# A change to a kernel

A Trainium2 kernel in raw Bass. Each change is traced through the code before it is run; then its result is given, and at the end why.

## The inputs

From the reference program:

~~~python
D_MODEL = 1024
BATCH = 1
SEQ = 256
DEPTH = 2
GRID_W = 64
CTX_LEN = 256
HEAD_DIM = 64
A_Q_HEADS = 8
A_KV_HEADS = 2
B_Q_HEADS = 8
B_KV_HEADS = 2
C_HEADS = 16
Q_BLOCK = 128
WINDOW = 128
NA_ROWS = 8
NA_COLS = 16
ROPE_THETA = 10000.0
D_FF = 2816
N_EXPERTS = 8
TOP_K = 2
D_FF_EXPERT = 3584
N_MOD = 6
EPS = 1e-6
NEG_INF = -1e30
ATTN_SCALE = HEAD_DIM ** -0.5
kernel_name = 'hybrid_dit_prefix_block'
_drawn_inputs = setup_inputs
def setup_inputs(seed: int = 0) -> dict:
    key = jax.random.key(seed)
    keys = iter(jax.random.split(key, 64))
    ne, no = (DEPTH + 1) // 2, DEPTH // 2
    in_even = (A_Q_HEADS + 2 * A_KV_HEADS + B_Q_HEADS + 2 * B_KV_HEADS) * HEAD_DIM
    mix_even = (A_Q_HEADS + B_Q_HEADS) * HEAD_DIM
    mix_odd = C_HEADS * HEAD_DIM
    def normal(shape, scale):
        return scale * jax.random.normal(next(keys), shape, jnp.float32)
    def gain(shape):
        return 1.0 + normal(shape, 0.05)
    return {
        'x': normal((BATCH, SEQ, D_MODEL), 1.0),
        'c': normal((BATCH, D_MODEL), 1.0),
        'ctx': normal((BATCH, CTX_LEN, D_MODEL), 1.0),
        'c_ctx': normal((D_MODEL,), 1.0),
        'e_w_mod': normal((ne, D_MODEL, N_MOD * D_MODEL), D_MODEL ** -0.5),
        'e_b_mod': normal((ne, N_MOD * D_MODEL), 0.02),
        'e_g_pre_mix': gain((ne, D_MODEL)),
        'e_g_post_mix': gain((ne, D_MODEL)),
        'e_g_pre_ffn': gain((ne, D_MODEL)),
        'e_g_post_ffn': gain((ne, D_MODEL)),
        'e_w_in': normal((ne, D_MODEL, in_even), D_MODEL ** -0.5),
        'e_w_out': normal((ne, mix_even, D_MODEL), mix_even ** -0.5),
        'e_g_q': gain((ne, HEAD_DIM)),
        'e_g_k': gain((ne, HEAD_DIM)),
        'e_sink': normal((ne, B_Q_HEADS), 0.5),
        'e_w_gate': normal((ne, D_MODEL, D_FF), D_MODEL ** -0.5),
        'e_w_up': normal((ne, D_MODEL, D_FF), D_MODEL ** -0.5),
        'e_w_down': normal((ne, D_FF, D_MODEL), D_FF ** -0.5),
        'o_w_mod': normal((no, D_MODEL, N_MOD * D_MODEL), D_MODEL ** -0.5),
        'o_b_mod': normal((no, N_MOD * D_MODEL), 0.02),
        'o_g_pre_mix': gain((no, D_MODEL)),
        'o_g_post_mix': gain((no, D_MODEL)),
        'o_g_pre_ffn': gain((no, D_MODEL)),
        'o_g_post_ffn': gain((no, D_MODEL)),
        'o_w_in': normal((no, D_MODEL, 3 * mix_odd), D_MODEL ** -0.5),
        'o_w_out': normal((no, mix_odd, D_MODEL), mix_odd ** -0.5),
        'o_rpb': normal((no, C_HEADS, 2 * NA_ROWS - 1, 2 * NA_COLS - 1), 0.1),
        'o_w_router': normal((no, D_MODEL, N_EXPERTS), D_MODEL ** -0.5),
        'o_w_gate': normal((no, N_EXPERTS, D_MODEL, D_FF_EXPERT), D_MODEL ** -0.5),
        'o_w_up': normal((no, N_EXPERTS, D_MODEL, D_FF_EXPERT), D_MODEL ** -0.5),
        'o_w_down': normal((no, N_EXPERTS, D_FF_EXPERT, D_MODEL), D_FF_EXPERT ** -0.5),
    }
def setup_inputs(seed=0):
    import zlib
    import numpy as np
    out = dict(_drawn_inputs(seed))
    spreads = {}
    factors = {'e_g_q': 8.0, 'e_g_k': 4.078, 'e_sink': 8.0, 'o_g_post_ffn': 2.94, 'o_rpb': 3.788}
    for name, (base, spread) in spreads.items():
        noise = np.random.default_rng([zlib.crc32(name.encode()), seed]).standard_normal(out[name].shape)
        drawn = base * np.exp(spread * noise) if base else spread * noise
        out[name] = __import__('jax').numpy.asarray(drawn.astype(out[name].dtype))
    for name, factor in factors.items():
        out[name] = (out[name] * factor).astype(out[name].dtype)
    return out
~~~

## The kernel

This version passes the check below. Parts that the changes do not touch are left out, as marked.

~~~python
from contextlib import ExitStack
import concourse.bass as bass
from concourse import mybir
import numpy as np
P = 128
D = 1024
KD = D // P
SEQ = 256
CTX = 256
TILES = (SEQ + CTX) // P
LAT_TILES = SEQ // P
GRID_W = 64
ROWS = SEQ // GRID_W
# ... lines 14 to 17 left out
EXPERTS = 8
QKV_E = 1536
GROUP_E = QKV_E // 2
QK_E = 10 * DH
HEADS_O = 16
# ... lines 23 to 26 left out
ROW_SHIFTS = 2 * ROWS - 1
# ... lines 28 to 35 left out
N = 512
SLOT = 4 * N
RAW = 6
SPLIT = 3
FFC = 256
# ... lines 41 to 43 left out
ITEM_COLS = 12
EVEN_BANKS = [(0, 1, 4, 5), (2, 3, 6, 7)]
ODD_BANKS = [(0, 1, 2, 7), (0, 1, 2, 7), (3, 4, 5, 6), (0, 1, 2, 7), (3, 4, 5, 6), (0, 1, 2, 7)]
# ... lines 47 to 63 left out
C_COL = C_ROPE + 4 * 32
C_IOTA = C_COL + GRID_W
C_TRI = C_IOTA + P
C_E8 = C_TRI + P
C_SEL = C_E8 + EXPERTS
C_ALL = C_SEL + 2
def shape_constants():
# ... lines 71 to 78 left out
    for t in range(2):
        token = t * P + i
        row, col = (token // GRID_W).astype(np.float32), (token % GRID_W).astype(np.float32)
# ... lines 82 to 95 left out
class Chain:
    def __init__(self, eng, sem):
        self.eng, self.sem, self.n = eng, sem, 0
    def add(self, ins):
        ins.then_inc(self.sem, 1)
        self.n = self.n + 1
    def wait(self):
        self.eng.wait_ge(self.sem, self.n)
def build(nc, a):
    with ExitStack() as ctx:
        def sem(name):
            return ctx.enter_context(nc.semaphore(name))
        def sems(prefix, names):
            return {n: sem(f"{prefix}_{n}") for n in names.split()}
        def sb(name, shape, dt=F32, scope=ctx):
            return scope.enter_context(nc.sbuf_tensor(name, shape, dt))
# ... lines 112 to 114 left out
        rpb_sb = sb("rpb_sb", [HEADS_O * ROW_SHIFTS, P])
        x_lat = sb("x_lat", [P, LAT_TILES, D])
        hh = sb("hh", [P, KD, N], F32R)
        hl = sb("hl", [P, KD, N], F32R)
        o_sb = sb("o_sb", [P, D])
        const = sb("const", [P, C_ALL])
        vt = sb("vt", [P, 2, 80])
        silu_c = sb("silu_c", [P, KD, 2])
        mod = sb("mod", [P, 2, N_MOD * KD, 2])
        coef_a = sb("coef_a", [P, 2, 2, KD, 2])
        coef_g = sb("coef_g", [P, 2, 2, KD, 2])
        qk_gain = sb("qk_gain", [P, 2, DH])
        sink = sb("sink", [P, 8])
# ... lines 128 to 134 stand in the diff
        neg_max = sb("neg_max", [P, 2, 8])
        sink_arg = sb("sink_arg", [P, 2, 8])
        sink_exp = sb("sink_exp", [P, 2, 8])
        exp_sum = sb("exp_sum", [P, 2, 8])
        exp_inv = sb("exp_inv", [P, 2, 8])
        with ExitStack() as even:
            x_ctx = sb("x_ctx", [P, 2, D], F32, even)
# ... lines 142 to 144 left out
            with ExitStack() as s:
                qkv = sb("qkv", [P, TILES, QKV_E], F32, s)
# ... lines 147 to 156 left out
        with ExitStack() as s:
# ... lines 158 to 160 left out
            o_bias = sb("o_bias", [P, 4, SEQ], F32, s)
            o_p = sb("o_p", [P, 2, 2, N], F32, s)
            o_pt = sb("o_pt", [P, 2, 2, N], F32, s)
        with ExitStack() as s:
            m_gate = sb("m_gate", [P, 1, D], F32, s)
            m_tmp = sb("m_tmp", [P, 2, D], F32, s)
            m_mod = sb("m_mod", [P, 2, KD, P], F32, s)
            m_acc = sb("m_acc", [P, 2, D], F32, s)
            h_hi = sb("h_hi", [P, 2, D], F32R, s)
            h_lo = sb("h_lo", [P, 2, D], F32R, s)
            m_silu = sb("m_silu", [P, 1, FFC], F32, s)
# ... lines 172 to 175 left out
            pick = sb("pick", [P, 2, P], F32R, s)
# ... lines 177 to 184 left out
            items = sb("items", [P, 7, ITEM_COLS], F32, s)
# ... lines 186 to 188 left out
            table = sb("table", [1, 16], I32, s)
        ps = ctx.enter_context(nc.psum_tensor("ps", [P, 8, N], F32))
        bias_dram = nc.dram_tensor("bias_scratch", [HEADS_O * ROW_SHIFTS, GRID_W, P], F32, kind="Internal").ap()
# ... lines 192 to 200 left out
        mods = sems("mod", "bc_hi bc_lo row turned taken")
        act_chain, dve_chain = sem("act_chain"), sem("dve_chain")
        st = sems("set", "vt silu_c vec coef0 coef1 pool")
        norms = [sems(f"norm{i}", "root xn xt t1 hi lo") for i in range(5)]
        router = sems("router", "logits back exp ex sel rank")
        gates = [sems(f"gate{i}", "bc sb") for i in range(5)]
        resids = [sems(f"resid{i}", "root x") for i in range(5)]
        gemms = [sems(f"gemm{i}", "act dve") for i in range(2)]
        ffns = [sems(f"ffn{i}", "silu h t hi lo") for i in range(3)]
        attns = [sems(f"attn{i}", "s nm p t pta ptd o osb ot oth otl") for i in range(2)]
        qk = sems("qk", "ssq root ready t act dve")
        bias = sems("bias", "rows wrote pool")
        bias_landed = [sem(f"bias_landed{i}") for i in range(4)]
        route_ready, pick_ready, gathered, ht_hi, ht_lo = (sem(n) for n in
# ... lines 215 to 217 left out
        acc_added = [sem(f"acc_added{t}") for t in range(2)]
        out_stored = sem("out_stored")
        def used(s, turns=0):
            return slot_used, turns * RAW + s + 1
        even_plan = {"groups": 2 * TILES, "even": True}
        odd_plan = {"groups": 4, "even": False}
        qkv_p = [[qkv[:, b, i * GROUP_E:i * GROUP_E + N] for i in range(2)] for b in range(2)]
        qkv_pt = [[qkv[:, 2 + b, i * GROUP_E:i * GROUP_E + N] for i in range(2)] for b in range(2)]
        def qkv_parts(n, t):
            src = ps[:, EVEN_BANKS[n % 2][t], :]
# ... lines 228 to 231 left out
            if n == 1:
                return [(qkv[:, t, N:GROUP_E], src[:, 0:256]),
                        (queries[1][:, 0], src[:, 256:512].rearrange("p (c d) -> p c d", d=DH))]
            return [(queries[1][:, 1], src[:, 0:256].rearrange("p (c d) -> p c d", d=DH)),
                    (qkv[:, t, GROUP_E + 8 * DH:QKV_E], src[:, 256:512])]
        def nkeys(plan, g):
            return N if not plan["even"] or g // 2 < LAT_TILES else CTX
        def has_sink(plan, g):
            return plan["even"] and g % 2 == 1
# ... lines 241 to 244 left out
        def qk_root():
            return qk_t[:, 9, 64:104]
        def attention_mod(at):
            return MIX_MODS + QK_MODS + at // 2
# ... lines 249 to 255 stand in the diff
                    mod_copy(attention_mod(at) - 1, 7)
                if at < pairs:
                    g, n = at // 4, nkeys(plan, at // 4)
                    act.wait_ge(s["nm"], at + 1)
                    if at >= 2:
                        act.wait_ge(s["t"], at - 1)
                    for i in range(2):
                        h = 2 * (at % 4) + i
                        ins = act.activation(buf(p, at % 2, i)[:, 0:n], ps[:, 2 * (at % 2) + i, 0:n], ACT.Exp,
                                             bias=neg_max[:, g % 2, h:h + 1], accum_out=exp_sum[:, g % 2, h:h + 1])
                    if has_sink(plan, g):
# ... lines 267 to 272 stand in the diff
                    act.activation(buf(pt, (at - 1) % 2, 0)[:, 0:n], ps[:, 4, 0:n], ACT.Copy).then_inc(s["pta"], 1)
                for half in range(2):
                    t = turned_out(at, half, pairs)
                    if t is not None:
                        act.wait_ge(s["ot"], 2 * t + half + 1)
                        act.activation(hh[:, 4 * half:4 * half + 4, t * P:(t + 1) * P],
                                       ps[:, 7, :].rearrange("p (k n) -> p k n", n=P), ACT.Copy).then_inc(s["oth"], 1)
                if plan["even"] and at < pairs:
                    split_to(mod_slot(MIX_MODS + QK_MODS) + at + 2)
        block = ctx.enter_context(nc.Block())
        @block.sync
        def _(sp):
            sp.dma_start(const[:], a["constants"]).then_inc(const_loaded, 16)
            for layer, rows in (("e", vrow0), ("o", vrow1)):
                sp.dma_start(rows[0:48, :], a[f"{layer}_b_mod"].rearrange("o (r p) -> (o r) p", p=P)).then_inc(vec_loaded, 16)
                for i, g in enumerate(("pre_mix", "post_mix", "pre_ffn", "post_ffn")):
                    sp.dma_start(rows[48 + 8 * i:56 + 8 * i, :],
                                 a[f"{layer}_g_{g}"].rearrange("o (r p) -> (o r) p", p=P)).then_inc(vec_loaded, 16)
            sp.dma_start(vrow0[80:88, :], a["c"].rearrange("o (r p) -> (o r) p", p=P)).then_inc(vec_loaded, 16)
            sp.dma_start(vrow0[88:96, :], a["c_ctx"].rearrange("(r p) -> r p", p=P)).then_inc(vec_loaded, 16)
            sp.dma_start(x_lat[:], a["x"].rearrange("o (t p) d -> p (o t) d", p=P)).then_inc(x_loaded, 16)
            sp.dma_start(x_ctx[:], a["ctx"].rearrange("o (t p) d -> p (o t) d", p=P)).then_inc(x_loaded, 16)
            def fill(s, pairs, turns=0):
                before = s - RAW
                if before >= 0:
                    sp.wait_ge(lo_ready, turns * RAW + before + 1)
                for dst, src in pairs:
                    sp.dma_start(dst, src).then_inc(raw_landed[s % RAW], 16)
            def fill_projection(s, w, n, half):
                dst = raw[:, s % RAW, :].rearrange("p (k n) -> p k n", n=N)
                src = w.rearrange("o (k p) n -> p (o k) n", p=P)[:, 4 * half:4 * half + 4, n * N:(n + 1) * N]
# ... lines 304 to 313 left out
            def swiglu_stream(first, chunks, wg, wu, wd, expert_k, expert_b, item_turns):
                def gu(s, kk, turns, j):
                    for half in range(2):
                        dst = raw[:, (s + half) % RAW, :].rearrange("p (k n) -> p k n", n=N)
# ... lines 318 to 320 left out
                def down(s, kk, turns, j):
                    dst = raw[:, s % RAW, :].rearrange("p (b n) -> p b n", n=D)
# ... lines 323 to 348 left out
            with sp.Fori(0, EXPERTS - 1) as i:
                swiglu_stream(MOE_S, CHUNKS_O, og, ou, od, i * KD, i * (D_FFE // P), i * turns_per_item)
            sp.wait_ge(route_ready, 1)
            n_items = sp.value_load(table[0:1, ITEM_COLS:ITEM_COLS + 1], min_val=EXPERTS, max_val=EXPERTS + 3)
            with sp.Fori(EXPERTS - 1, n_items) as i:
                e = sp.value_load(table[0:1, bass.ds(i, 1)], min_val=0, max_val=EXPERTS - 1)
                swiglu_stream(MOE_S, CHUNKS_O, og, ou, od, e * KD, e * (D_FFE // P), i * turns_per_item)
# ... lines 356 to 364 stand in the diff
            pool.memset(eps[:], EPS).then_inc(st["pool"], 1)
            pool.memset(rpb_sb[:], 0.0).then_inc(st["pool"], 1)
            for i, name in enumerate(("e_g_q", "e_g_k")):
                pool.dma_start(qk_gain[:, i, :], bass.AP(a[name].tensor, 0, [[0, P], [1, DH]])).then_inc(misc_loaded, 16)
            pool.dma_start(sink[:], bass.AP(a["e_sink"].tensor, 0, [[0, P], [1, 8]])).then_inc(misc_loaded, 16)
            pool.dma_start(w_router[:], a["o_w_router"].rearrange("o (k p) e -> p (o k) e", p=P)).then_inc(misc_loaded, 16)
            pool.wait_ge(st["pool"], 3)
            for h in range(HEADS_O):
                r0 = NA_ROWS - ROWS
                pool.dma_start(rpb_sb[h * ROW_SHIFTS:(h + 1) * ROW_SHIFTS, GRID_W - NA_COLS:GRID_W - NA_COLS + RPB_W],
                               a["o_rpb"][0, h, r0:r0 + ROW_SHIFTS, :]).then_inc(bias["rows"], 16)
            pool.wait_ge(bias["rows"], 16 * HEADS_O)
            n_rows = HEADS_O * ROW_SHIFTS
            pool.dma_start(bass.AP(bias_dram.tensor, 0, [[GRID_W * P, n_rows], [P, GRID_W], [1, P]]),
                           bass.AP(rpb_sb, 0, [[P, n_rows], [0, GRID_W], [1, P]])).then_inc(bias["wrote"], 16)
            pool.wait_ge(bias["wrote"], 16)
            def mask_unit(u):
                pool.wait_ge(bias_landed[u % 4], 32 * (u // 4 + 1))
                v = o_bias[:, u % 4, :].rearrange("p (k c) -> p k c", c=GRID_W)
# ... lines 384 to 403 stand in the diff
            ahead = [0]
            def hi(s, turns=0):
                act.wait_ge(raw_landed[s % RAW], turns * 32 + 32 * (s // RAW + 1))
                if s >= SPLIT:
                    act.wait_ge(*used(s - SPLIT, turns))
                act.activation(whi[:, s % SPLIT, :], raw[:, s % RAW, :], ACT.Copy).then_inc(hi_ready, 1)
            def split_to(s):
# ... lines 411 to 416 left out
            def mod_copy(c, bank):
# ... lines 418 to 420 left out
                act.activation(mod_row[:, c % 2, :], ps[:, bank, :], ACT.Copy).then_inc(mods["row"], 1)
            def rms(src, col, signal):
                chain.wait()
                chain.add(act.activation(o_sb[:], src, ACT.Square, accum_out=ssq[:, col:col + 1]))
# ... lines 425 to 430 stand in the diff
                        act.wait_ge(x_ready[0], x_ready[1] + i - i0 + 1)
                    rms(x_tile(t), 4 + i, m["root"])
            def norm_hi(m, tiles, mod_tile, i0=0, dst=None):
                for i, t in enumerate(tiles, i0):
                    if dst is None:
                        act.wait_ge(m["t1"], i + 1)
                        act.activation(hh[:, :, t * P:(t + 1) * P], mod_tile[:, i % 2], ACT.Copy).then_inc(m["hi"], 1)
                    else:
                        act.wait_ge(router["back"], i + 1)
                        act.activation(dst[:, i, :], ps[:, 2 + 2 * i:4 + 2 * i, :].rearrange("p b n -> p (b n)"),
                                       ACT.Copy).then_inc(m["hi"], 1)
            def gate(g, dst, rows=(0,), banks=(6, 4)):
                for n, (j, bank) in enumerate(zip(rows, banks)):
                    act.wait_ge(g["bc"], n + 1)
                    act.activation(dst[:, j, :], bank_pair(bank), ACT.Copy).then_inc(g["sb"], 1)
# ... lines 446 to 449 left out
            def swiglu(f, first, m_tiles, silu, hth):
                def silu_chunk(kk, turns):
                    act.wait_ge(*used(first + (3 * kk if kk else 1), turns))
                    act.activation(silu[:], ps[:, 0:m_tiles, 0:FFC], ACT.Silu).then_inc(f["silu"], 1)
# ... lines 454 to 484 left out
            act.activation(silu_c[:], ps[:, 0, 80:96].rearrange("p (j k) -> p k j", j=2), ACT.Silu).then_inc(st["silu_c"], 1)
# ... lines 486 to 490 left out
            for c in range(MIX_MODS):
                split_to(mod_slot(c) + 3)
                mod_copy(c, c % 2)
                split_to(mod_slot(c) + 4)
            norm_hi(norms[0], range(TILES), f_mod)
            for n in range(3):
                split_to(WIN0_S + 2 * n + 3)
                for t in range(2):
                    act.wait_ge(*used(WIN0_S + 2 * n + 1))
                    for dst, src in qkv_parts(n, t):
                        ins = act.activation(dst, src, ACT.Copy)
                    ins.then_inc(gemms[0]["act"], 1)
                split_to(WIN0_S + 2 * n + 4)
            spread_conditioning()
            split_to(mod_slot(MIX_MODS) + 3)
            act.wait_ge(qk["ssq"], 1)
            act.activation(qk_root(), qk_ssq(), ACT.Sqrt, scale=1.0 / DH, bias=eps[:, 0:1]).then_inc(qk["root"], 1)
            for c in range(MIX_MODS, MIX_MODS + QK_MODS):
# ... lines 509 to 521 stand in the diff
            def gates_and_roots():
                gate(gates[1], f_gate, (0,), (6,))
                gate(gates[2], f_gate, (1,), (4,))
                norm_roots(norms[2], (2, 3), x_ready=(resids[0]["x"], 2))
            swiglu_all(ffns[0], FFA_S, 2, CHUNKS_E, f_silu, f_hth, 0, gates_and_roots,
                       lambda: norm_hi(norms[2], (2, 3), f_mod))
            resid_roots(resids[1], 2, lambda i: used(FFB_S - 1), lambda i: bank_pair(3 + 2 * i))
            swiglu_all(ffns[1], FFB_S, 2, CHUNKS_E, f_silu, f_hth, 0,
                       lambda: norm_roots(norms[3], (0, 1), x_ready=(resids[1]["x"], 0)),
                       lambda: norm_hi(norms[3], (0, 1), f_mod))
            ahead[0] = WIN1_S + 2
# ... lines 533 to 538 stand in the diff
                    act.wait_ge(*used(WIN1_S + 2 * n + 1))
                    src = ps[:, ODD_BANKS[n][b], :]
                    if n < 2:
                        ins = act.activation(o_q[:, 4 * n + b, :], src[:, 0:SEQ], ACT.Copy, scale=SCALE)
                    elif n < 4:
                        ins = act.activation(o_k[:, 4 * (n - 2) + b, :], src, ACT.Copy)
                    else:
                        ins = act.activation(o_v[:, b, (n - 4) * N:(n - 3) * N], src, ACT.Copy)
# ... lines 547 to 571 stand in the diff
                def put_turn():
                    act.wait_ge(put_turned, i + 1)
                    act.activation(put_t[:].rearrange("p t n -> p (t n)"), ps[:, 4, 0:2 * P], ACT.Copy).then_inc(put_t_ready, 1)
                swiglu_all(ffns[2], MOE_S, 1, CHUNKS_O, m_silu, m_hth, i * (ITEM_SLOTS // RAW), after_second=put_turn)
                ht(i + 1)
                act.wait_ge(*used(MOE_S + ITEM_SLOTS - 1, i * (ITEM_SLOTS // RAW)))
                act.activation(m_y, ps[:, 2:4, :].rearrange("p b n -> p (b n)"), ACT.Copy).then_inc(y_copied, 1)
            resid_roots(resids[4], 2, lambda i: (acc_added[i], n_items + 2), lambda i: m_acc[:, i, :])
        @block.vector
        def _(dve):
            chain = Chain(dve, dve_chain)
            ahead = [0]
            def lo(s, turns=0):
# ... lines 585 to 587 left out
            def split_to(s):
# ... lines 589 to 598 left out
            def mod_take(c, bank):
                layer, n, m = c // (MODS // 2), c % (MODS // 2), mods
                dve.wait_ge(m["turned"], c + 1)
                src = ps[:, bank, 0:8].rearrange("p (b j) -> p b j", j=2)
                dve.tensor_tensor(mod[:, layer, 4 * n:4 * n + 4, :], src,
                                  vt[:, layer, 4 * n:4 * n + 4].unsqueeze(2).to_broadcast([P, 4, 2]), ALU.add).then_inc(m["taken"], 1)
            def coefficients(layer, i, norm=True, gate=True):
                ready = st[f"coef{layer}"]
                if norm:
                    pre = vt[:, layer, 48 + 16 * i:56 + 16 * i].unsqueeze(2).to_broadcast([P, KD, 2])
                    dve.scalar_tensor_tensor(coef_a[:, layer, i], mod[:, layer, 8 * (1 + 3 * i):8 * (2 + 3 * i)], 1.0, pre,
                                             ALU.add, ALU.mult).then_inc(ready, 1)
                if gate:
                    post = vt[:, layer, 56 + 16 * i:64 + 16 * i].unsqueeze(2).to_broadcast([P, KD, 2])
                    dve.tensor_tensor(coef_g[:, layer, i], mod[:, layer, 8 * (2 + 3 * i):8 * (3 + 3 * i)], post,
                                      ALU.mult).then_inc(ready, 1)
            def norm_parts(m, tiles, layer, which, xn, mod_tile, banks, i0=0, dst=None):
                def scale(i):
                    dve.wait_ge(m["root"], i + 1)
                    chain.add(dve.reciprocal(rstd[:, 4 + i:5 + i], root[:, 4 + i:5 + i]))
                    chain.wait()
                    if i >= 2:
                        dve.wait_ge(m["xt"], i - 1)
                    dve.tensor_scalar(xn[:, i % 2, :], x_tile(tiles[i - i0]), rstd[:, 4 + i:5 + i], None,
                                      ALU.mult).then_inc(m["xn"], 1)
                def modulate(i):
                    j = 0 if tiles[i - i0] < LAT_TILES else 1
                    dve.wait_ge(m["xt"], i + 1)
                    if i >= 2 and dst is None:
                        dve.wait_ge(m["hi"], i - 1)
                        dve.wait_ge(m["lo"], i - 1)
                    for k in range(KD):
                        ins = dve.tensor_scalar(mod_tile[:, i % 2, k, :],
                                                ps[:, banks[i % len(banks)] + k // 4, (k % 4) * P:(k % 4 + 1) * P],
                                                coef_a[:, layer, which, k, j:j + 1], mod[:, layer, 24 * which + k, j:j + 1],
                                                ALU.mult, ALU.add)
                    ins.then_inc(m["t1"], 1)
                def split(i):
                    t = tiles[i - i0]
                    dve.wait_ge(m["hi"], i + 1)
                    if dst is None:
                        dve.tensor_tensor(hl[:, :, t * P:(t + 1) * P], mod_tile[:, i % 2],
                                          hh[:, :, t * P:(t + 1) * P].bitcast(F32), ALU.subtract).then_inc(m["lo"], 1)
                    else:
                        dve.tensor_tensor(dst[1][:, i, :], bank_pair(2 + 2 * i),
                                          dst[0][:, i, :].bitcast(F32), ALU.subtract).then_inc(m["lo"], 1)
                return scale, modulate, split
            def norm_ffn(m, tiles, layer, which, i0=0):
                scale, modulate, split = norm_parts(m, tiles, layer, which, f_tmp, f_mod, (3, 5), i0)
# ... lines 648 to 655 left out
            def resid(r, tiles, g, y_of, gate_tile, tmp, i0=0):
                for i, t in enumerate(tiles, i0):
                    dve.wait_ge(r["root"], i + 1)
                    chain.add(dve.reciprocal(rstd[:, i:i + 1], root[:, i:i + 1]))
                    chain.wait()
# ... lines 661 to 664 left out
                    chain.wait()
                    dve.tensor_tensor(x_tile(t), x_tile(t), tmp[:, i % 2, :], ALU.add).then_inc(r["x"], 1)
            def swiglu_body(f, first, m_tiles, silu, h, hth, htl):
                def body(kk, turns, between=None):
# ... lines 669 to 672 left out
                    dve.tensor_tensor(h[:], silu[:], ps[:, 0:m_tiles, FFC:N], ALU.mult).then_inc(f["h"], 1)
# ... lines 674 to 678 left out
                    dve.tensor_tensor(htl[:, kk % 2].rearrange("p b n -> p (b n)"), ps[:, m_tiles, 0:cols],
                                      hth[:, kk % 2].rearrange("p b n -> p (b n)").bitcast(F32),
                                      ALU.subtract).then_inc(f["lo"], 1)
# ... lines 682 to 694 left out
            def attention(s, plan, p, pt):
                pairs = 4 * plan["groups"]
                for at in range(pairs + 6):
                    if at < pairs:
# ... lines 699 to 703 left out
                        if has_sink(plan, g):
                            chain.add(ins)
                            chain.wait()
                            chain.add(dve.tensor_tensor(nm, nm, neg_sink[:, h:h + 2], ALU.min))
                            chain.wait()
                            ins = dve.tensor_tensor(sink_arg[:, g % 2, h:h + 2], nm, sink[:, h:h + 2], ALU.add)
                        ins.then_inc(s["nm"], 1)
                    if 1 <= at <= pairs:
                        n = nkeys(plan, (at - 1) // 4)
                        dve.wait_ge(s["t"], at)
                        dve.tensor_copy(buf(pt, (at - 1) % 2, 1)[:, 0:n], ps[:, 5, 0:n]).then_inc(s["ptd"], 1)
# ... lines 715 to 717 left out
                    if last >= 0 and last % 4 == 3 and last < pairs:
# ... lines 719 to 721 left out
                        if has_sink(plan, g):
                            chain.add(dve.tensor_tensor(total, total, sink_exp[:, g % 2, :], ALU.add))
                            chain.wait()
# ... lines 725 to 728 left out
                        chain.wait()
                        dve.tensor_tensor(o_sb[:, (g % 2) * N:(g % 2 + 1) * N].rearrange("p (h d) -> p h d", d=DH),
                                          ps[:, 6, :].rearrange("p (h d) -> p h d", d=DH),
                                          exp_inv[:, g % 2, :].unsqueeze(2).to_broadcast([P, 8, DH]),
                                          ALU.mult).then_inc(s["osb"], 1)
# ... lines 734 to 752 left out
            scale, modulate, split = norm_parts(norms[0], range(TILES), 0, 0, f_tmp, f_mod, (2, 4, 6, 2))
# ... lines 754 to 784 left out
            chain.wait()
# ... lines 786 to 788 left out
            ins.then_inc(qk["ssq"], 1)
# ... lines 790 to 792 left out
            for t in range(TILES):
                split_to(mod_slot(MIX_MODS + t) + 3)
                v = qkv[:, t, 0:QK_E].rearrange("p (h d) -> p h d", d=DH)
                chain.wait()
                chain.add(dve.tensor_tensor(v, v, qk_inv[:, 10 * t:10 * t + 10].unsqueeze(2).to_broadcast([P, 10, DH]), ALU.mult))
                chain.wait()
# ... lines 799 to 805 left out
                chain.wait()
                for g in range(2 if t < LAT_TILES else 0):
# ... lines 808 to 814 left out
                    chain.wait()
# ... lines 816 to 824 left out
            for i in range(1, 10, 2):
                dve.wait_ge(qk["t"], i + 1)
                dve.tensor_scalar(qk_t[:, i, :], ps[:, 1 + i % 6, :], SCALE if i % 5 < 4 else 1.0, None,
                                  ALU.mult).then_inc(qk["dve"], 1)
# ... lines 829 to 835 left out
            scale, modulate, split = norm_parts(norms[1], (0, 1), 0, 1, f_tmp, f_mod, (0, 2))
# ... lines 837 to 849 left out
            scales, modulates = norm_ffn(norms[3], (2, 3), 1, 0, 2)
            scales()
            for n in range(6):
                split_to(WIN1_S + 2 * n + 3)
                for b in range(2, 4):
                    dve.wait_ge(*used(WIN1_S + 2 * n + 1))
                    src = ps[:, ODD_BANKS[n][b], :]
                    if n < 2:
                        ins = dve.tensor_scalar(o_q[:, 4 * n + b, :], src[:, 0:SEQ], SCALE, None, ALU.mult)
                    elif n < 4:
                        ins = dve.tensor_copy(o_k[:, 4 * (n - 2) + b, :], src)
                    else:
                        ins = dve.tensor_copy(o_v[:, b, (n - 4) * N:(n - 3) * N], src)
                    ins.then_inc(gemms[1]["dve"], 1)
                if n == 0:
                    modulates()
                split_to(WIN1_S + 2 * n + 4)
# ... lines 867 to 879 stand in the diff
            chain.wait()
            for t in range(2):
                chain.add(dve.max(top[:, t, :], logits[:, t, :]))
            chain.wait()
# ... lines 884 to 886 left out
            chain.wait()
# ... lines 888 to 890 left out
            chain.wait()
            chain.add(dve.reciprocal(gw[:, :, 2:3], gw[:, :, 2:3]))
            chain.wait()
            chain.add(dve.tensor_tensor(gw[:, :, 3:4], gw[:, :, 1:2], gw[:, :, 2:3], ALU.mult))
            for t in range(2):
                chain.add(dve.tensor_scalar(hot[:, t, 0, :], e8, top_f[:, t, 0:1], None, ALU.is_equal))
                chain.wait()
                dve.scalar_tensor_tensor(items[:, 2 + t, 0:EXPERTS], e8, top_f[:, t, 1:2], hot[:, t, 0, :], ALU.is_equal,
                                         ALU.add).then_inc(router["sel"], 1)
                chain.add(dve.tensor_scalar(hot[:, t, 1, :], e8, top_f[:, t, 1:2], gw[:, t, 3:4], ALU.is_equal, ALU.mult))
# ... lines 901 to 912 stand in the diff
                chain.add(dve.tensor_tensor(over[:, step + 1, 4:12], over[:, step, 4:12], over[:, step, 4 - d:12 - d], ALU.add))
            for j in range(4):
                chain.wait()
                chain.add(dve.scalar_tensor_tensor(over_hot[:, j, :], over[:, 3, 4:12], float(j + 1), over[:, 0, 4:12],
                                                   ALU.is_equal, ALU.mult))
                chain.wait()
                chain.add(dve.tensor_tensor(over_tmp[:], items[:, :, 0:EXPERTS],
                                            over_hot[:, j, :].unsqueeze(1).to_broadcast([P, 7, EXPERTS]), ALU.mult))
                chain.wait()
                chain.add(dve.tensor_reduce(items[:, :, EXPERTS + j], over_tmp[:], AX_X, ALU.add))
            chain.wait()
            chain.add(dve.tensor_scalar(items[:, 0:2, EXPERTS:ITEM_COLS], items[:, 0:2, EXPERTS:ITEM_COLS], float(P), None,
                                        ALU.subtract))
# ... lines 926 to 945 stand in the diff
                    dve.wait_ge(scattered, i * 2 + t + 1)
                    dve.wait_ge(acc_added[t], i + 1)
                    dve.tensor_tensor(m_acc[:, t, :], m_acc[:, t, :], ps[:, 4 + 2 * t:6 + 2 * t, :].rearrange("p b n -> p (b n)"),
                                      ALU.add).then_inc(acc_added[t], 1)
            with dve.Fori(0, n_items) as i:
                def in_head():
                    add_scattered(i)
                    for t in range(2):
                        dve.tensor_scalar(put[:, t, :], iota, items[:, t, bass.ds(i, 1)], items[:, 4 + t, bass.ds(i, 1)],
                                          ALU.is_equal, ALU.mult).then_inc(put_ready, 1)
                    make_pick(i + 1)
                swiglu_all(ffns[2], MOE_S, 1, CHUNKS_O, m_silu, m_h, m_hth, m_htl, i * (ITEM_SLOTS // RAW), after_first=in_head)
                ht(i + 1)
            add_scattered(n_items)
            resid(resids[4], (0, 1), ((gates[4]["sb"], 1),), lambda i: m_acc[:, i, :], m_gate, m_tmp)
        @block.tensor
        def _(pe):
# ... lines 963 to 984 left out
            def mod_turn(c, bank):
                pe.wait_ge(mods["row"], c + 1)
# ... lines 987 to 998 left out
            def norm(m, n, banks, xn, i0=0):
                for i in range(i0, i0 + n):
                    pe.wait_ge(m["xn"], i + 1)
                    before = [b for b in range(i) if banks[b % len(banks)] == banks[i % len(banks)]]
                    if before:
                        pe.wait_ge(m["t1"], before[-1] + 1)
                    for k in range(KD):
                        ins = pe.transpose(ps[:, banks[i % len(banks)] + k // 4, (k % 4) * P:(k % 4 + 1) * P],
                                           xn[:, i % 2, k * P:(k + 1) * P], ident)
                    ins.then_inc(m["xt"], 1)
            def broadcast_gate(g, layer, which, streams, bank=6):
                for n, j in enumerate(streams):
                    for k in range(KD):
                        ins = pe.matmul(ps[:, bank - 2 * n + k // 4, (k % 4) * P:(k % 4 + 1) * P],
                                        coef_g[:, layer, which, k, j:j + 1].to_broadcast([P, P]), ident,
                                        start=True, stop=True)
                    ins.then_inc(g["bc"], 1)
# ... lines 1016 to 1030 left out
            def swiglu(f, first, m_tiles, chunks, h, hth, htl, y_bank, item_turns=0, after_first=None, after_second=None,
# ... lines 1032 to 1051 left out
                def down(kk, s, turns, start=False, stop=False):
                    use(s, turns)
                    pe.wait_ge(f["hi"], turns * 2 + kk + 1)
                    pe.wait_ge(f["lo"], turns * 2 + kk + 1)
# ... lines 1056 to 1086 left out
            def attention(s, plan, p, pt):
                pairs = 4 * plan["groups"]
                def scores(at):
# ... lines 1090 to 1092 left out
                    for i in range(2):
# ... lines 1094 to 1106 left out
                        else:
# ... lines 1108 to 1110 left out
                            pe.wait_ge(bias["pool"], 2 * at + i + 1)
# ... lines 1112 to 1174 left out
                pe.wait_ge(s["otl"], plan["groups"])
# ... lines 1176 to 1193 left out
            pe.wait_ge(qk["ready"], TILES)
            for i in range(10):
# ... lines 1196 to 1198 left out
                for t in range(TILES):
                    src = qkv[:, t, GROUP_E * g + P * c:GROUP_E * g + P * (c + 1)]
# ... lines 1201 to 1207 left out
            pe.wait_ge(gates[0]["sb"], 2)
            project(WOUT0_S, 2, range(TILES), lambda n, t: 2 * t + n)
            norm(norms[1], 2, (0, 2), f_tmp)
            def ffn_gates():
                pe.wait_ge(resids[0]["x"], TILES)
                broadcast_gate(gates[1], 0, 1, (0,))
                broadcast_gate(gates[2], 0, 1, (1,), 4)
            def norm_context():
                pe.wait_ge(gates[1]["sb"], 1)
                pe.wait_ge(gates[2]["sb"], 1)
# ... lines 1218 to 1220 left out
            swiglu(ffns[1], FFB_S, 2, CHUNKS_E, f_h, f_hth, f_htl, 3, tok0=SEQ, tile_ready=norms[2]["lo"],
                   after_turn=lambda: norm(norms[3], 2, (3, 5), f_tmp), y_free=(norms[3]["t1"], 2))
            pe.wait_ge(norms[3]["lo"], 2)
            for n in range(6):
                if n == 1:
                    norm(norms[3], 2, (3, 5), f_tmp, 2)
                if n == 2:
                    pe.wait_ge(norms[3]["lo"], TILES)
# ... lines 1229 to 1245 left out
                                              k == 0, k == KD - 1)
                    ins.then_inc(slot_used, 1)
            pe.wait_ge(gemms[1]["act"], 12)
            pe.wait_ge(gemms[1]["dve"], 12)
            attention(attns[1], odd_plan, o_p, o_pt)
# ... lines 1251 to 1257 stand in the diff
                for k in range(KD):
# ... lines 1259 to 1268 stand in the diff
            pe.matmul(ps[:, 6, 16:24], tri, sel[0], start=True, stop=True)
            pe.matmul(ps[:, 6, 24:32], ones[:], sel[0], start=True, stop=False)
            pe.matmul(ps[:, 6, 24:32], tri, sel[1], start=False, stop=True)
            pe.matmul(ps[:, 6, 32:40], ones[:], sel[0], start=True, stop=False)
            pe.matmul(ps[:, 6, 32:40], ones[:], sel[1], start=False, stop=True).then_inc(router["rank"], 1)
            def gather(i):
                pe.wait_ge(pick_ready, i * 2 + 2)
                for part, src in enumerate((h_hi, h_lo)):
                    for k in range(KD):
                        for t in range(2):
                            ins = pe.matmul(ps[:, 4 + 2 * part + k // 4, (k % 4) * P:(k % 4 + 1) * P],
                                            src[:, t, k * P:(k + 1) * P], pick[:, t, :], start=(t == 0), stop=(t == 1))
# ... lines 1281 to 1286 stand in the diff
            def scatter(i):
                pe.wait_ge(y_copied, i + 1)
                pe.wait_ge(put_t_ready, i + 1)
                for t in range(2):
# ... lines 1291 to 1293 left out
            with pe.Fori(0, n_items) as i:
                pe.wait_ge(ht_hi, i + 1)
                pe.wait_ge(ht_lo, i + 1)
                def turn_put():
                    pe.wait_ge(put_ready, i * 2 + 2)
                    pe.wait_ge(acc_added[0], i + 2)
# ... lines 1300 to 1302 left out
                def gather_next():
                    pe.wait_ge(acc_added[1], i + 2)
# ... lines 1305 to 1308 left out
            pe.wait_ge(ht_hi, n_items + 1)
            pe.wait_ge(ht_lo, n_items + 1)
# ... lines 1311 to 1329 left out
~~~

## The check

Each version is built for the chip and then run in the instruction-level simulator with its race detector on. The run must end, and the outputs must be finite and agree with the reference within bounds. A version can fail by a data race, a semaphore race, a deadlock, NaN or inf, wrong values, a read of memory that it has not written, or a refusal by the build. The simulator fills memory that was never written with NaN and refuses most reads of bytes that still belong to an earlier tile. The race detector takes semaphore waits and drains, with what follows from them, as order. Queue order serves between TensorE's matmuls and transposes, except in the row-tile case below; on another engine it does not order a compute instruction's write after an earlier compute instruction's read, whatever the distance. It also counts as data races, when nothing orders them, two engines on one PSUM bank and 32-partition quadrant, reads included; two matmuls from different row tiles of one tiling mode into one bank and quadrant; and two Pool instructions in which different Q7 cores both read or both write the same 16 partitions, the cores being counted from each operand's start partition. A wait on an engine's compute instruction covers its earlier compute instructions. Most reads of SBUF or PSUM bytes last written under another tensor's name are refused, padding included.

## Change 1, to the kernel above

~~~diff
--- before.py
+++ after.py
@@ -128,7 +128,7 @@
         neg_sink = sb("neg_sink", [P, 8])
         ones = sb("ones", [P, P])
         eps = sb("eps", [P, 1])
-        ssq = sb("ssq", [P, 8])
+        ssq = sb("ssq", [P, 9])
         root = sb("root", [P, 8])
         rstd = sb("rstd", [P, 8])
         w_router = sb("w_router", [P, KD, EXPERTS])
@@ -249,7 +249,7 @@
         def turned_out(at, half, pairs):
             last = at - 3 - 2 * half
             return last // 8 if 0 <= last < pairs and last % 8 == 7 else None
-        def attention_act(act, s, plan, p, pt, mod_copy, split_to):
+        def attention_act(act, s, plan, p, pt, mod_copy, split_to, load_bias):
             pairs = 4 * plan["groups"]
             for at in range(pairs + 6):
                 if plan["even"] and 2 <= at <= pairs and at % 2 == 0:
@@ -267,6 +267,9 @@
                         h = 2 * (at % 4)
                         ins = act.activation(sink_exp[:, g % 2, h:h + 2], sink_arg[:, g % 2, h:h + 2], ACT.Exp)
                     ins.then_inc(s["p"], 1)
+                    if not plan["even"] and at + 2 < pairs:
+                        load_bias(2 * at + 4)
+                        load_bias(2 * at + 5)
                 if 1 <= at <= pairs:
                     n = nkeys(plan, (at - 1) // 4)
                     act.wait_ge(s["t"], at)
@@ -356,9 +359,10 @@
             for ahead in range(2):
                 dst = raw[:, (MOE_S + ahead) % RAW, :].rearrange("p (k n) -> p k n", n=N)
                 fill(MOE_S + ahead, [(dst[:, 0:2], og[:, 0:2, 0:N]), (dst[:, 2:4], og[:, 2:4, 0:N])], n_items * turns_per_item)
-            sp.wait_ge(resids[4]["x"], 2)
-            sp.dma_start(a["out"].rearrange("o (t p) d -> p (o t) d", p=P), x_lat[:]).then_inc(out_stored, 16)
-            sp.wait_ge(out_stored, 16)
+            for t in range(LAT_TILES):
+                sp.wait_ge(resids[4]["x"], t + 1)
+                sp.dma_start(a["out"].rearrange("o (t p) d -> p (o t) d", p=P)[:, t, :], x_lat[:, t, :]).then_inc(out_stored, 16)
+            sp.wait_ge(out_stored, 16 * LAT_TILES)
         @block.gpsimd
         def _(pool):
             pool.memset(ones[:], 1.0).then_inc(st["pool"], 1)
@@ -384,20 +388,8 @@
                 m = bass.AP(const, C_COL, [[C_ALL, P], [0, ROWS], [1, GRID_W]])
                 pool.tensor_tensor(v, v, m, ALU.add).then_inc(bias["pool"], 1)
             pool.wait_ge(const_loaded, 16)
-            pool.wait_ge(norms[3]["lo"], TILES)
             for u in range(2 * HEADS_O):
-                t, h = u // HEADS_O, u % HEADS_O
-                if u >= 4:
-                    pool.wait_ge(attns[1]["s"], (u - 4) // 2 + 1)
-                for r2 in range(2):
-                    row = 2 * t + r2
-                    src = bass.AP(bias_dram.tensor, (h * ROW_SHIFTS + ROWS - 1 - row) * GRID_W * P + GRID_W - 1,
-                                  [[P - 1, GRID_W], [GRID_W * P, ROWS], [1, GRID_W]])
-                    pool.dma_start(o_bias[r2 * GRID_W:(r2 + 1) * GRID_W, u % 4, :].rearrange("p (k c) -> p k c", c=GRID_W),
-                                   src).then_inc(bias_landed[u % 4], 16)
-                if u >= 1:
-                    mask_unit(u - 1)
-            mask_unit(2 * HEADS_O - 1)
+                mask_unit(u)
         @block.scalar
         def _(act):
             chain = Chain(act, act_chain)
@@ -425,6 +417,17 @@
                 chain.wait()
                 act.activation(root[:, col:col + 1], ssq[:, col:col + 1], ACT.Sqrt, scale=1.0 / D,
                                bias=eps[:, 0:1]).then_inc(signal, 1)
+            def load_bias(u):
+                t, h = u // HEADS_O, u % HEADS_O
+                for r2 in range(2):
+                    row = 2 * t + r2
+                    src = bass.AP(bias_dram.tensor, (h * ROW_SHIFTS + ROWS - 1 - row) * GRID_W * P + GRID_W - 1,
+                                  [[P - 1, GRID_W], [GRID_W * P, ROWS], [1, GRID_W]])
+                    act.dma_start(o_bias[r2 * GRID_W:(r2 + 1) * GRID_W, u % 4, :].rearrange("p (k c) -> p k c", c=GRID_W),
+                                  src).then_inc(bias_landed[u % 4], 16)
+            def load_table(func):
+                chain.wait()
+                chain.add(act.activation(ssq[:, 8:9], eps[:], func))
             def norm_roots(m, tiles, i0=0, x_ready=None):
                 for i, t in enumerate(tiles, i0):
                     if x_ready is not None:
@@ -509,13 +512,15 @@
                 split_to(mod_slot(c) + 3)
                 mod_copy(c, 7 * (c % 2))
                 split_to(mod_slot(c) + 4)
+            load_table(ACT.Exp)
             for i in range(0, 10, 2):
                 act.wait_ge(qk["t"], i + 1)
                 act.activation(qk_t[:, i, :], ps[:, 1 + i % 6, :], ACT.Copy,
                                scale=SCALE if i % 5 < 4 else 1.0).then_inc(qk["act"], 1)
-            attention_act(act, attns[0], even_plan, qkv_p, qkv_pt, mod_copy, split_to)
+            attention_act(act, attns[0], even_plan, qkv_p, qkv_pt, mod_copy, split_to, load_bias)
             gate(gates[0], f_gate, (0, 1))
             split_to(WOUT0_S + 5)
+            load_table(ACT.Sqrt)
             resid_roots(resids[0], TILES, lambda i: used(WOUT0_S + 3), lambda i: bank_pair(2 * i))
             norm_roots(norms[1], (0, 1), x_ready=(resids[0]["x"], 0))
             norm_hi(norms[1], (0, 1), f_mod)
@@ -533,6 +538,7 @@
             resid_roots(resids[2], 2, lambda i: used(WIN1_S - 1), lambda i: bank_pair(3 + 2 * i))
             split_to(WIN1_S + 2)
             norm_roots(norms[3], (2, 3), 2, (resids[2]["x"], 0))
+            load_table(ACT.Exp)
             for n in range(6):
                 split_to(WIN1_S + 2 * n + 3)
                 for b in range(2):
@@ -547,25 +553,30 @@
                     ins.then_inc(gemms[1]["act"], 1)
                 if n == 0:
                     norm_hi(norms[3], (2, 3), f_mod, 2)
+                if n == 3:
+                    act.wait_ge(bias["wrote"], 16)
+                    act.wait_ge(norms[3]["lo"], TILES)
+                    for u in range(4):
+                        load_bias(u)
                 split_to(WIN1_S + 2 * n + 4)
-            attention_act(act, attns[1], odd_plan, o_p, o_pt, mod_copy, split_to)
+            attention_act(act, attns[1], odd_plan, o_p, o_pt, mod_copy, split_to, load_bias)
             gate(gates[3], m_gate)
             split_to(WOUT1_S + 5)
+            load_table(ACT.Sqrt)
             resid_roots(resids[3], 2, lambda i: used(WOUT1_S + 3), lambda i: bank_pair(2 * i))
             norm_roots(norms[4], (0, 1), x_ready=(resids[3]["x"], 0))
             norm_hi(norms[4], (0, 1), m_mod, dst=h_hi)
-            gate(gates[4], m_gate, (0,), (0,))
             act.wait_ge(router["exp"], 1)
             act.activation(gw[:, :, 1:2], gw[:, :, 0:1], ACT.Exp).then_inc(router["ex"], 1)
             def ht(i):
                 act.wait_ge(gathered, i + 1)
                 act.activation(hh[:, :, 0:P], ps[:, 4:6, :].rearrange("p b (k n) -> p (b k) n", n=P), ACT.Copy).then_inc(ht_hi, 1)
             ht(0)
+            gate(gates[4], m_gate, (0,), (0,))
             act.wait_ge(acc_added[0], 1)
             act.activation(m_y, m_acc[:, 0, :], ACT.Copy).then_inc(y_copied, 1)
             act.activation(put_t[:].rearrange("p t n -> p (t n)"), m_acc[:, 0, 0:2 * P], ACT.Copy).then_inc(put_t_ready, 1)
-            chain.add(act.activation(m_silu[:], m_acc[:, 0:1, 0:FFC], ACT.Silu))
-            chain.wait()
+            load_table(ACT.Silu)
             act.wait_ge(route_ready, 1)
             n_items = act.value_load(table[0:1, ITEM_COLS:ITEM_COLS + 1], min_val=EXPERTS, max_val=EXPERTS + 3)
             with act.Fori(0, n_items) as i:
@@ -867,13 +878,11 @@
             attention(attns[1], odd_plan, o_p, o_pt)
             split_to(WOUT1_S + 5)
             resid(resids[3], (0, 1), ((gates[3]["sb"], 1),), lambda i: bank_pair(2 * i), m_gate, m_tmp)
-            scale, modulate, split = norm_parts(norms[4], (0, 1), 1, 1, m_tmp, m_mod, (0, 0), dst=(h_hi, h_lo))
+            scale, modulate, split = norm_parts(norms[4], (0, 1), 1, 1, m_tmp, m_mod, (0, 4), dst=(h_hi, h_lo))
             scale(0)
             scale(1)
             modulate(0)
             modulate(1)
-            split(0)
-            split(1)
             e8 = const[:, C_E8:C_SEL]
             dve.wait_ge(router["logits"], 2)
             chain.add(dve.tensor_copy(logits[:], ps[:, 6, 0:16].rearrange("p (t e) -> p t e", e=EXPERTS)))
@@ -901,12 +910,28 @@
                 chain.wait()
                 chain.add(dve.scalar_tensor_tensor(items[:, 4 + t, 0:EXPERTS], hot[:, t, 0, :], gw[:, t, 2:3], hot[:, t, 1, :],
                                                    ALU.mult, ALU.add))
-            chain.add(dve.tensor_copy(items[:, 6, 0:EXPERTS], e8))
+            split(0)
+            split(1)
             chain.add(dve.memset(over[:], 0.0))
             dve.wait_ge(router["rank"], 1)
             chain.add(dve.tensor_copy(items[:, 0:2, 0:EXPERTS], ps[:, 6, 16:32].rearrange("p (t e) -> p t e", e=EXPERTS)))
+            iota = const[:, C_IOTA:C_TRI]
+            def make_pick(i):
+                for t in range(2):
+                    ins = dve.tensor_scalar(pick[:, t, :], iota, items[:, t, bass.ds(i, 1)], items[:, 2 + t, bass.ds(i, 1)],
+                                            ALU.is_equal, ALU.mult)
+                    ins.then_inc(pick_ready, 1)
+            def ht(i):
+                dve.wait_ge(ht_hi, i + 1)
+                dve.tensor_copy(hl[:, :, 0:P], ps[:, 6:8, :].rearrange("p b (k n) -> p (b k) n", n=P)).then_inc(ht_lo, 1)
             chain.wait()
             chain.add(dve.tensor_scalar(over[:, 0, 4:12], ps[:, 6, 32:40], float(P), None, ALU.is_gt))
+            chain.wait()
+            make_pick(0)
+            for t in range(2):
+                dve.memset(m_acc[:, t, :], 0.0).then_inc(acc_added[t], 1)
+            chain.add(dve.tensor_copy(items[:, 6, 0:EXPERTS], e8))
+            chain.wait()
             for step in range(3):
                 chain.wait()
                 d = 1 << step
@@ -926,20 +951,10 @@
             chain.add(dve.tensor_copy(table[0:1, 0:ITEM_COLS], items[0:1, 6, :]))
             dve.tensor_scalar(table[0:1, ITEM_COLS:ITEM_COLS + 1], over[0:1, 3, 11:12], float(EXPERTS), None,
                               ALU.add).then_inc(route_ready, 1)
-            iota = const[:, C_IOTA:C_TRI]
-            def make_pick(i):
-                for t in range(2):
-                    ins = dve.tensor_scalar(pick[:, t, :], iota, items[:, t, bass.ds(i, 1)], items[:, 2 + t, bass.ds(i, 1)],
-                                            ALU.is_equal, ALU.mult)
-                    ins.then_inc(pick_ready, 1)
-            def ht(i):
-                dve.wait_ge(ht_hi, i + 1)
-                dve.tensor_copy(hl[:, :, 0:P], ps[:, 6:8, :].rearrange("p b (k n) -> p (b k) n", n=P)).then_inc(ht_lo, 1)
-            make_pick(0)
             dve.wait_ge(gathered, 1)
             ht(0)
-            for t in range(2):
-                dve.memset(m_acc[:, t, :], 0.0).then_inc(acc_added[t], 1)
+            chain.wait()
+            dve.wait_ge(route_ready, 1)
             n_items = dve.value_load(table[0:1, ITEM_COLS:ITEM_COLS + 1], min_val=EXPERTS, max_val=EXPERTS + 3)
             def add_scattered(i):
                 for t in range(2):
@@ -1251,7 +1266,7 @@
             broadcast_gate(gates[3], 1, 0, (0,))
             project(WOUT1_S, 2, range(LAT_TILES), lambda n, t: 2 * t + n)
             m = norms[4]
-            norm(m, 2, (0, 0), m_tmp)
+            norm(m, 2, (0, 4), m_tmp)
             pe.wait_ge(misc_loaded, 64)
             for i in range(2):
                 pe.wait_ge(m["t1"], i + 1)
@@ -1259,10 +1274,10 @@
                     ins = pe.matmul(ps[:, 6, 8 * i:8 * i + 8], m_mod[:, i, k, :], w_router[:, k, :],
                                     start=(k == 0), stop=(k == KD - 1))
                 ins.then_inc(router["logits"], 1)
+            for i in range(2):
                 for k in range(KD):
                     ins = pe.transpose(ps[:, 2 + 2 * i + k // 4, (k % 4) * P:(k % 4 + 1) * P], m_mod[:, i, k, :], ident)
                 ins.then_inc(router["back"], 1)
-            broadcast_gate(gates[4], 1, 1, (0,), 0)
             pe.wait_ge(router["sel"], 2)
             tri = const[:, C_TRI:C_E8]
             sel = [items[:, 2 + t, 0:EXPERTS] for t in range(2)]
@@ -1281,6 +1296,7 @@
                 ins.then_inc(gathered, 1)
             pe.wait_ge(m["lo"], 2)
             gather(0)
+            broadcast_gate(gates[4], 1, 1, (0,), 0)
             pe.wait_ge(gates[4]["sb"], 1)
             pe.wait_ge(route_ready, 1)
             n_items = pe.value_load(table[0:1, ITEM_COLS:ITEM_COLS + 1], min_val=EXPERTS, max_val=EXPERTS + 3)
~~~

### Trace

1. Hunks in diff order.
 - `ssq` goes from [P, 8] to [P, 9].
 - `attention_act` takes `load_bias`. In the odd plan it calls it for units 2·at+4 and 2·at+5, touching `o_bias` and `bias_landed`.
 - SP stores the output in two DMAs on `resids[4]["x"]` and `out_stored`.
 - Pool loses the bias DMAs, its `norms[3]["lo"]` wait and its `attns[1]["s"]` wait. Only `mask_unit(u)` stays.
 - ACT gains `load_bias`, `load_table` and five table calls. Units 0..3 load at n == 3. `gate(gates[4])` moves after `ht(0)`, and the warm-up Silu into `m_silu` goes.
 - DVE: norms[4] banks become (0, 4). `split`, `make_pick(0)`, the `m_acc` memsets and the `items[:, 6]` copy move. A `route_ready` wait appears before `value_load`.
 - PE: `norm(m, 2, (0, 4))`, the logits loop is separated from the "back" transposes, and `broadcast_gate(gates[4])` follows `gather(0)`.

2. `load_table`: does it race on `ssq[:, 8:9]`? Each call does `chain.wait()` before `chain.add(...)`, so successive writes to column 8 are ordered by `act_chain`. The printed `rms` calls use columns up to 4 + 3 = 7, and nothing printed reads column 8. The input is `eps`, filled by `pool.memset(eps[:], EPS)` and already read on ACT as the bias of earlier Sqrts. Exp, Sqrt and Silu of 1e-6 are finite. Growth is 4 bytes per partition.

3. First bias loads. Removed with the Pool block are `pool.wait_ge(norms[3]["lo"], TILES)` and, for u ≥ 4, a wait on `attns[1]["s"]`. Is `o_bias` written over live older bytes? ACT at n == 3 does `act.wait_ge(norms[3]["lo"], TILES)` before `load_bias(0..3)`. That value comes from DVE's last split, which waited on ACT's `hi` and, through modulate, on PE's `xt`. It is the same gate Pool had. `bias["wrote"]` ≥ 16 orders the read of `bias_dram` after the DMA that fills it, and a DMA's full 16 means its data landed.

4. Can that ACT wait hang? PE runs `norm(norms[3], 2, (3, 5), f_tmp, 2)` at n == 1. DVE modulates at n == 0, after its first copies. ACT gives `hi` at n == 0. PE itself waits for `lo` ≥ TILES at n == 2, before the products ACT copies at n == 2. The value is therefore reached before ACT's n == 3 point matters.

5. Bias slot reuse. Pair at uses units 2at and 2at+1, as PE's `bias["pool"], 2 * at + i + 1` shows.
 - At at = 0 ACT waits `nm` ≥ 1, then loads units 4 and 5 into slots 0 and 1. `nm` 1 is DVE's result over pair 0's finished scores, so PE has read slots 0 and 1, and Pool masked them earlier.
 - At at = 6, units 16 and 17 replace 12 and 13 in slots 0 and 1 after `nm` ≥ 7.
 - The last trip is at = 13, units 30 and 31; at = 14 fails `at + 2 < pairs`.
 
 All 32 units load once.

6. Can `bias_landed` be met by the wrong increments? Unit u has two DMAs of 16 and its wait is 32·(u//4 + 1). For u = 4 the value is 64 on semaphore 0. Its DMAs issue only after pair 0's scores, which follow Pool's wait for 32. Two units never share an in-flight semaphore. Each 64-partition half is 4·64 = 256 columns, so the slot is wholly written before Pool reads it.

7. Deadlock in attention? Scores of pair at+2 reuse banks 2·(at%2) and so need the exponentials of pair at. The load for at+2 sits directly behind those on ACT and before the `t` wait for at+1. PE's exact order is left out, but the bias never depends on anything later than `nm` at+1.

8. Norms[4] in banks 4, 5. With (0, 4), `before` is empty for i = 1, so the `t1` wait disappears. Who last read banks 4 and 5? ACT (`pta`) and DVE (`ptd`) in attention. PE passed `otl` ≥ groups, a DVE instruction later than every `ptd`, behind `oth` and so behind ACT's last `pta`. Project writes 2t+n = 0..3 and gates[3] writes 6, 7. Norm i = 0 reuses banks 0, 1, read by DVE's and ACT's resid work. PE waits `xn` first, which DVE signals after that resid.

9. Separated logits and transposes. The transposes for i = 1 write banks 4, 5, which DVE's `modulate(1)` reads. PE has waited `t1` ≥ 2 in the logits loop, so those reads are finished. For i = 0, banks 2, 3 belonged to resid tile 1, also done. DVE copies logits out of bank 6 while PE writes 2..5. PE returns to bank 6 only after `sel` ≥ 2, issued on DVE after the logits copy.

10. Moved splits. ACT copies banks 2, 3 then 4, 5 on "back" and gives `hi`; DVE's `split` waits for it. Does this wait in a circle? ACT does `norm_hi` before the router Exp, and "back" needs PE and DVE's earlier `t1`. DVE gets `ex`, emits `sel`, then splits. PE's rank products need `sel`, not `lo`. No cycle forms.

11. Early `make_pick(0)` reads `items[:, t, 0]` and `items[:, 2 + t, 0]`. The first is chained, and the new `chain.wait()` before `make_pick(0)` covers it. The second increments `router["sel"]` itself, with chained DVE instructions behind it. The Trainium skill's Vector page says its pipeline flush does not make a same-engine read-after-write safe, so a wait is needed. DVE waits `router["rank"]` ≥ 1, and PE raised that after `sel` ≥ 2, so the write is ordered. The later overflow code writes only columns 8..11, so column 0 already has its final value.

12. `gather(0)` writes banks 4..7. `lo` ≥ 2 covers both split reads and, through `hi`, ACT's. `pick_ready` ≥ 2 comes after the chain wait that covers the rank copy and the `over` read of bank 6. The Trainium skill's PSUM page makes two engines in one bank and quadrant a collision even for reads: ACT's `ht` is on 4, 5 and DVE's on 6, 7 after `ht_hi`.

13. `items[:, 6]` is now copied after the pick, and `chain.wait()` follows before `over_tmp` reads `items[:, :, 0:EXPERTS]`. The `over` steps also wait on the chain. The `m_acc` memsets come before ACT's `acc_added[0]` ≥ 1 reads; DVE's own loop waits `acc_added[t]`.

14. Gate 4. PE gathers, then broadcasts into banks 0, 1, last read by `modulate(0)` under `t1`. ACT does `ht(0)` on `gathered`, then `gate`. PE waits `sb` afterwards. Both engines meet in the same order. `m_gate`'s old reader, resid 3, finished before `resids[3]["x"]`, which ACT waited for in `norm_roots`.
 `m_y`'s definition is left out. Its write follows `gathered`, which covers PE's reads of `m_mod` and `m_tmp`.

15. DVE's `value_load` reads `table` after `chain.wait()` and `route_ready` ≥ 1, covering both writes. Removing the Silu leaves no reader of `m_silu` before the loop fills it.

16. Output: tile t is stored after `x` ≥ t+1, its last write, while DVE touches the other tile. The final wait is 32 for two DMAs of 16.

17. Nothing followed leads to a failure. The riskiest new access is the early `make_pick(0)` read of `items[:, 2 + t]`, closed by `dve.wait_ge(router["rank"], 1)` behind PE's `sel` wait. Next is the transposes in banks 4, 5, closed by `t1` ≥ 2. The forecast is a pass, with residual doubt in the left-out lines.

Verdict before the run: it passes the check (chance of passing: 87 in 100).

### Result

The version passed the check.

## Why change 1 passed

A near version failed with a data race:

~~~text
RaceCondition: Single-core race (core 0)
READ(table) without proper synchronization with prior op WRITE(table) which is DVE instruction #693, but this READ is only synchronized with DVE instructions through #690.
Prior Instruction I-3488 : DVE TensorScalarPtr out=[dt.int32@table_set+12:[[16, 1], [1, 1]]] in=[dt.float32@over_set+47:[[48, 1], [1, 1]], 8] op0=AluOpType.add reverse0=False op1=AluOpType.bypass reverse1=False apply_transpose=False is_tensor_scalar_addr=False is_scalar_tensor_tensor=False is_tensor_tensor_scan=False negate_second_output=False  update:S[route_ready]++1
[cut]
~~~

From that version to this one:

~~~diff
--- before.py
+++ after.py
@@ -954,4 +954,6 @@
             dve.wait_ge(gathered, 1)
             ht(0)
+            chain.wait()
+            dve.wait_ge(route_ready, 1)
             n_items = dve.value_load(table[0:1, ITEM_COLS:ITEM_COLS + 1], min_val=EXPERTS, max_val=EXPERTS + 3)
             def add_scattered(i):
~~~

The place easiest to break was DVE's own read of `table`. The change moves `make_pick(0)` and the `m_acc` memsets ahead of the overflow code, so after the two `table` writes DVE only waits `gathered`, runs `ht(0)` and reaches `dve.value_load(table[0:1, ITEM_COLS:ITEM_COLS + 1], ...)`.

The near version had nothing more there. Its message names the write `update:S[route_ready]++1`, DVE instruction #693, and says the read is synchronized only through #690. The operand `table_set+12` is the item count at `ITEM_COLS` = 12.

This version adds `chain.wait()` and `dve.wait_ge(route_ready, 1)`. The first covers the chained `tensor_copy` into `table[0:1, 0:ITEM_COLS]`; the second covers the count, which increments `route_ready` and not `act_chain` or `dve_chain`.

The rule comes from the check and the message: on one engine, queue order does not order this read after the write; a semaphore wait or an explicit drain must. The Trainium skill's Vector page supports it, saying that DVE's pipeline flush does not make a same-engine read-after-write safe. In the kernel before the change no direct wait on `route_ready` is printed on DVE; the order came by a longer path. There `make_pick(0)` stood after the `table` writes, PE's `gather(0)` waits `pick_ready` ≥ 2 and raises `gathered`, and DVE waits `gathered` ≥ 1 before the load; a wait on an engine's compute instruction covers its earlier compute instructions. With `make_pick(0)` ahead of the writes, `gathered` no longer covers them.

On a chip. No chip run of this version is shown, and a pass in the simulator leaves that open.

The trace in hindsight. The forecast was right. Step 15 decided it: it named `chain.wait()` and `route_ready` ≥ 1 as covering both `table` writes, which the near run confirms for the count. Step 17 ranked `make_pick(0)` riskiest instead; the run shows the `table` read was the tighter place.

Step 6 is sound: "Its DMAs issue only after pair 0's scores" holds through `nm` ≥ 1, and its value 64 recounts as 32·(4//4 + 1). Step 5's sixteen pairs and last load at 13 recount: 13 + 2 = 15 < 16.

Steps 7 and 8 lean on left-out PE and DVE lines, step 14 on the unprinted `m_y`. The pass settles those for the checker only.

To carry over. When a change moves work from between a DVE write and a later DVE `value_load` of the same bytes, check that a wait that covers that write, on its own semaphore or on something raised after it, still stands before the load.
